# A change to a kernel

A Trainium2 kernel in Tile. Each change is traced through the code before it is run; then its result is given, and at the end why.

## The inputs

From the reference program:

~~~python
D_MODEL = 2048
BATCH = 1
SEQ = 256
DEPTH = 2
DEC_BATCH = 1
DEC_SEQ = 32
PAST_LEN = 256
CHUNK = 64
Q_BLOCK = 128
N_MIXERS = 2
N_RG = (DEPTH + 1) // 2
N_ATTN = DEPTH // 2
D_RNN = D_MODEL
RG_BLOCKS = 16
RG_BLK = D_RNN // RG_BLOCKS
RG_CONV_W = 4
RG_C = 8.0
N_HEADS = 8
HEAD_DIM = D_MODEL // (2 * N_HEADS)
D_ATT = 2 * N_HEADS * HEAD_DIM
D_FF = 5632
FFN_CONV_W = 3
EPS = 1e-6
NEG_INF = -1e30
kernel_name = "hybrid_rglru_diffattn_convffn_stream_step"
_drawn_inputs = setup_inputs
def setup_inputs(seed: int = 0) -> dict:
    key = jax.random.key(seed)
    ks = jax.random.split(key, 32)
    f32 = jnp.float32
    nrm = lambda k, shape, s: jax.random.normal(k, shape, f32) * s
    u_lam = jax.random.uniform(ks[13], (N_RG, D_RNN), f32, minval=0.9, maxval=0.999)
    return {
        "x_prompt": nrm(ks[0], (BATCH, SEQ, D_MODEL), 1.0),
        "x_sample": nrm(ks[1], (DEC_BATCH, DEC_SEQ, D_MODEL), 1.0),
        "state_rglru_conv": nrm(ks[2], (N_RG, DEC_BATCH, RG_CONV_W - 1, D_RNN), 1.0),
        "state_rglru_h": nrm(ks[3], (N_RG, DEC_BATCH, D_RNN), 0.5),
        "cache_attn_k": nrm(ks[4], (N_ATTN, DEC_BATCH, PAST_LEN, 2 * N_HEADS, HEAD_DIM), 1.0),
        "cache_attn_v": nrm(ks[5], (N_ATTN, DEC_BATCH, PAST_LEN, N_HEADS, 2 * HEAD_DIM), 1.0),
        "state_ffn_conv": nrm(ks[6], (DEPTH, DEC_BATCH, FFN_CONV_W - 1, 2 * D_FF), 1.0),
        "rg_norm": 1.0 + nrm(ks[7], (N_RG, D_MODEL), 0.02),
        "rg_w_in": nrm(ks[8], (N_RG, D_MODEL, 2 * D_RNN), D_MODEL ** -0.5),
        "rg_conv_w": nrm(ks[9], (N_RG, RG_CONV_W, D_RNN), RG_CONV_W ** -0.5),
        "rg_conv_b": nrm(ks[10], (N_RG, D_RNN), 0.01),
        "rg_gate_w": nrm(ks[11], (N_RG, RG_BLOCKS, RG_BLK, 2 * RG_BLK), RG_BLK ** -0.5),
        "rg_gate_b": nrm(ks[12], (N_RG, RG_BLOCKS, 2 * RG_BLK), 0.01),
        "rg_log_lambda": jnp.log(u_lam) - jnp.log1p(-u_lam),
        "rg_w_out": nrm(ks[14], (N_RG, D_RNN, D_MODEL), D_RNN ** -0.5),
        "at_norm": 1.0 + nrm(ks[15], (N_ATTN, D_MODEL), 0.02),
        "at_w_qkv": nrm(ks[16], (N_ATTN, D_MODEL, 3 * D_ATT), D_MODEL ** -0.5),
        "at_lambda": nrm(ks[17], (N_ATTN, 4, HEAD_DIM), 0.1),
        "at_subln": 1.0 + nrm(ks[18], (N_ATTN, 2 * HEAD_DIM), 0.02),
        "at_w_out": nrm(ks[19], (N_ATTN, D_ATT, D_MODEL), D_ATT ** -0.5),
        "ffn_norm": 1.0 + nrm(ks[20], (DEPTH, D_MODEL), 0.02),
        "ffn_w_up": nrm(ks[21], (DEPTH, D_MODEL, 2 * D_FF), D_MODEL ** -0.5),
        "ffn_conv_w": nrm(ks[22], (DEPTH, FFN_CONV_W, 2 * D_FF), FFN_CONV_W ** -0.5),
        "ffn_conv_b": nrm(ks[23], (DEPTH, 2 * D_FF), 0.01),
        "ffn_w_down": nrm(ks[24], (DEPTH, D_FF, D_MODEL), D_FF ** -0.5),
        "final_norm": 1.0 + nrm(ks[25], (D_MODEL,), 0.02),
    }
def setup_inputs(seed=0):
    import zlib
    import numpy as np
    out = dict(_drawn_inputs(seed))
    spreads = {}
    factors = {'rg_gate_b': 8.0,
     'at_norm': 2.732,
     'at_subln': 5.736,
     'ffn_conv_b': 4.666,
     'final_norm': 2.722}
    for name, (base, spread) in spreads.items():
        noise = np.random.default_rng([zlib.crc32(name.encode()), seed]).standard_normal(out[name].shape)
        drawn = base * np.exp(spread * noise) if base else spread * noise
        out[name] = __import__('jax').numpy.asarray(drawn.astype(out[name].dtype))
    for name, factor in factors.items():
        out[name] = (out[name] * factor).astype(out[name].dtype)
    return out
~~~

## The kernel

This version passes the check below.

~~~python
import math
from contextlib import ExitStack
import numpy as np
import concourse.bacc as bacc
import concourse.bass as bass
import concourse.tile as tile
from concourse import bass_utils, mybir
from concourse.masks import make_identity
F32 = mybir.dt.float32
F32R = mybir.dt.float32r
I32 = mybir.dt.int32
AF = mybir.ActivationFunctionType
OP = mybir.AluOpType
AX = mybir.AxisListType
P = 128
D = 2048
NS, NP = 32, 256
T = NS + NP
KC = D // P
DFF = 5632
NF = DFF // P
HALF = NF // 2
NH = 8
EPS = 1e-6
NEG = -1e30
LAM0 = 0.8 - 0.6 * math.exp(-0.3 * 1)
SCALE = 128.0 ** -0.5
REC_W = 296
REC_N = 292
REC_P = 36
UP_W = 292
UP_N = 290
UP_P = 34
RG_COLS = {}
FF_COLS = {}
def _cols(table, parts):
    off = 0
    for name, n in parts:
        table[name] = (off, n)
        off += n
    return off
N_RG = _cols(RG_COLS, [("norm", KC), ("cw", 4 * KC), ("cb", KC), ("gb", 2 * KC), ("ll", KC),
                       ("h0", KC), ("hist", 3 * KC), ("an", KC), ("sub", 2), ("fin", KC)])
N_FF = _cols(FF_COLS, [("n0", KC), ("n1", KC)]
             + [(f"{k}{l}", n * 2 * NF) for l in range(2) for k, n in (("w", 3), ("b", 1), ("h", 2))])
class Stream:
    def __init__(self):
        self.units = []
        self.pending = []
        self.done = set()
        self.seq = 0
    def at(self, due, fn):
        self.pending.append((due, self.seq, fn))
        self.seq += 1
    def chain(self, base, *stages):
        if stages:
            lag, fn = stages[0]
            def run():
                fn()
                self.chain(base, *stages[1:])
            self.at(base + lag, run)
    def run_due(self, now):
        while True:
            ready = [e for e in self.pending if e[0] <= now]
            if not ready:
                return
            e = min(ready, key=lambda a: (a[0], a[1]))
            self.pending.remove(e)
            e[2]()
    def force(self, keys):
        while any(k not in self.done for k in keys):
            e = min(self.pending, key=lambda a: (a[0], a[1]))
            self.pending.remove(e)
            e[2]()
def trunk(ctx, tc, d, prefetch=5, ahead=3):
    nc = tc.nc
    S = Stream()
    const = ctx.enter_context(tc.tile_pool(name="const", bufs=1))
    main = ctx.enter_context(tc.tile_pool(name="main", bufs=1))
    wpool = ctx.enter_context(tc.tile_pool(name="wpool", bufs=4))
    com = ctx.enter_context(tc.tile_pool(name="com", bufs=2))
    pacc = ctx.enter_context(tc.tile_pool(name="pacc", bufs=4, space=bass.MemoryType.PSUM))
    psS = ctx.enter_context(tc.tile_pool(name="psS", bufs=1, space=bass.MemoryType.PSUM))
    psA = ctx.enter_context(tc.tile_pool(name="psA", bufs=2, space=bass.MemoryType.PSUM))
    xx = [main.tile([P, 2 * T], F32, tag=f"x{c}", name=f"x{c}") for c in range(KC // 2)]
    x = [xx[c // 2][:, (c % 2) * T:(c % 2 + 1) * T] for c in range(KC)]
    xh = [main.tile([P, T], F32R, tag=f"xh{c}", name=f"xh{c}") for c in range(KC)]
    xl = [main.tile([P, T], F32R, tag=f"xl{c}", name=f"xl{c}") for c in range(KC)]
    Hh = [main.tile([P, T], F32R, tag=f"Hh{c}", name=f"Hh{c}") for c in range(KC)]
    Hl = [main.tile([P, T], F32R, tag=f"Hl{c}", name=f"Hl{c}") for c in range(KC)]
    crg = const.tile([P, N_RG], F32, tag="crg", name="crg")
    cff = const.tile([P, N_FF], F32, tag="cff", name="cff")
    ones = const.tile([P, P], F32, tag="ones", name="ones")
    ident = const.tile([P, P], F32, tag="ident", name="ident")
    lam = const.tile([P, 4], F32, tag="lam", name="lam")
    spc = const.tile([P, 5, KC], F32, tag="spc", name="spc")
    subc = const.tile([P, 2], F32, tag="subc", name="subc")
    st_conv = const.tile([P, KC, 2, 3], F32, tag="st_conv", name="st_conv")
    st_h = const.tile([P, KC, 2], F32, tag="st_h", name="st_h")
    st_ff = const.tile([P, 2 * NF, 2, 2], F32, tag="st_ff", name="st_ff")
    def rg(name, i, n=1):
        o = RG_COLS[name][0] + i
        return crg[:, o:o + n]
    def ff(name, i, n=1):
        o = FF_COLS[name][0] + i
        return cff[:, o:o + n]
    def r32(t):
        return t.bitcast(F32)
    def split(hi, lo, src):
        nc.scalar.activation(hi, src, AF.Copy)
        nc.vector.tensor_sub(lo, src, r32(hi))
    def norm_hi(c, gcol):
        nc.scalar.activation(xh[c], x[c], AF.Copy, scale=gcol)
    def norm_lo(c, gcol, key):
        nc.vector.scalar_tensor_tensor(xl[c], x[c], gcol, r32(xh[c]), op0=OP.mult, op1=OP.subtract)
        S.done.add((key, c))
    acc_box = {}
    def norm_sq(c, odd=False):
        sq = com.tile([P, T], F32, tag="sq", name="sq", bufs=4)
        nc.scalar.activation(sq, x[c], AF.Square)
        if c == 0:
            acc_box["a"] = com.tile([P, T], F32, tag="ssq", name="ssq", bufs=1)
            nc.gpsimd.tensor_copy(acc_box["a"], sq)
        elif odd:
            if c == 1:
                acc_box["b"] = rgp.tile([P, T], F32, tag="t", name="ssq1", bufs=4)
                nc.vector.tensor_copy(acc_box["b"], sq)
            else:
                nc.vector.tensor_add(acc_box["b"], acc_box["b"], sq)
        elif c == KC - 1:
            acc_box["b"] = sq
        else:
            nc.gpsimd.tensor_add(acc_box["a"], acc_box["a"], sq)
    def rsqrt_steps(total, n, tag):
        v = com.tile([P, T], F32, tag="nv", name="nv", bufs=1)
        z = com.tile([P, T], F32, tag="nz", name="nz", bufs=1)
        y = com.tile([P, T], F32, tag=tag, name=tag, bufs=1)
        def guess():
            nc.vector.tensor_scalar(v, total, 1.0 / n, EPS, op0=OP.mult, op1=OP.add)
            nc.vector.tensor_scalar(y.bitcast(I32), v.bitcast(I32), -0.5, float(0x5F3759DF),
                                    op0=OP.mult, op1=OP.add)
        def cubic():
            nc.vector.tensor_mul(z, y, y)
            nc.vector.tensor_mul(z, z, v)
            nc.vector.scalar_tensor_tensor(z, z, -10.0 / 3.0, z, op0=OP.add, op1=OP.mult)
            nc.vector.scalar_tensor_tensor(y, z, 5.0, y, op0=OP.add, op1=OP.mult)
        def newton():
            nc.vector.tensor_mul(z, y, y)
            nc.vector.scalar_tensor_tensor(z, z, -0.5 * (3.0 / 8.0) ** 3, v, op0=OP.mult, op1=OP.mult)
            nc.vector.scalar_tensor_tensor(y, z, 1.5 * 3.0 / 8.0, y, op0=OP.add, op1=OP.mult)
        return y, guess, cubic, newton
    rb_box = {}
    def norm_row(key):
        ps = psA.tile([P, 512], F32, tag="A", name="ssq_ps")
        nc.tensor.matmul(ps[:, :T], ones, acc_box["a"], start=True, stop=False)
        nc.tensor.matmul(ps[:, :T], ones, acc_box["b"], start=False, stop=True)
        rb_box["r"], *steps = rsqrt_steps(ps[:, :T], D, "rb")
        for f in steps:
            f()
        S.done.add((key, "r"))
    def evac_scaled(dst, ps, key):
        S.force([(key, "r")])
        nc.vector.tensor_mul(dst, ps, rb_box["r"][:, :ps.shape[-1]])
    def tile_units(src, m, k0, cuts, hi, lo, need, done, bank=None):
        st = {"ps": None, "bank": bank}
        out = []
        n = sum(cuts)
        a = 0
        for w in cuts:
            ks = list(range(a, a + w))
            out.append(dict(src=src[m, :, (k0 + a) * P:(k0 + a + w) * P], ks=ks, hi=hi, lo=lo, st=st,
                            first=a == 0, last=a + w == n, need=[need(k) for k in ks], done=done,
                            pre=None))
            a += w
        return out
    def phase(tiles, group):
        out = []
        head, rest = tiles[:group], tiles[group:]
        for i in range(max(len(t) for t in head)):
            for t in head:
                if i < len(t):
                    out.append(t[i])
        for t in rest:
            out += t
        S.units += out
        return out
    def residual_done(m, gcol, key, final, late=0):
        def done(i, ps):
            def s1():
                nc.vector.tensor_add(x[m], x[m], ps[:, :T])
                if final is None:
                    return
                if final:
                    norm_sq(m)
                    nc.scalar.activation(x[m], x[m], AF.Copy, scale=gcol)
                    S.done.add((key, m))
                    return
                if late == 0:
                    s2()
                else:
                    S.at(i + 1 + late, s2)
            def s2():
                norm_hi(m, gcol)
                norm_sq(m)
                S.at(i + 2 + late, lambda: norm_lo(m, gcol, key))
            S.at(i + 1, s1)
            if final is not None and m == KC - 1:
                S.at(i + 3, lambda: norm_row(key))
        return done
    rgp_cm = tc.tile_pool(name="rgp", bufs=2)
    rgp = rgp_cm.__enter__()
    pools = {"rg": (rgp_cm, rgp)}
    recbuf = [rgp.tile([P, REC_W], F32, tag=f"rec{i}", name=f"rec{i}", bufs=1) for i in range(2)]
    lamb = rgp.tile([P, 4, P], F32, tag="lamb", name="lamb", bufs=1)
    rgs = {}
    gws = {}
    def gate_weights_load(n):
        raw = rgp.tile([P, 256], F32, tag="gwr", name="gwr")
        nc.sync.dma_start(raw, d["w_gate"][n])
        gws[n] = raw
    def gate_weights_split(n):
        hi = rgp.tile([P, 256], F32R, tag="gwh", name="gwh")
        lo = rgp.tile([P, 256], F32R, tag="gwl", name="gwl")
        split(hi, lo, gws[n])
        gws[n] = (hi, lo)
    def rec_done(n):
        def done(i, ps):
            buf = recbuf[n % 2]
            e = rgs[n] = {}
            k = n % 2
            def s1():
                gate_weights_load(n)
                nc.gpsimd.tensor_copy(buf[:, 0:3], rg("hist", 3 * n, 3))
                S.force([("n0", "r")])
                rb = rb_box["r"]
                nc.vector.tensor_mul(buf[:, 3:35], ps[:, 0:NS], rb[:, 0:NS])
                nc.vector.tensor_mul(buf[:, 39:295], ps[:, NS:T], rb[:, NS:T])
                e["xc"] = rgp.tile([P, REC_N], F32, tag="xc", name="xc", bufs=4)
                nc.scalar.activation(e["xc"], buf[:, 0:REC_N], AF.Identity,
                                     scale=rg("cw", n), bias=rg("cb", n))
                nc.gpsimd.tensor_copy(st_conv[:, n, 0, :], buf[:, 292:295])
                nc.gpsimd.tensor_copy(st_conv[:, n, 1, :], buf[:, 32:35])
            def s2():
                for t in range(1, 4):
                    nc.vector.scalar_tensor_tensor(e["xc"], buf[:, t:t + REC_N], rg("cw", t * KC + n),
                                                   e["xc"], op0=OP.mult, op1=OP.add)
            def s3():
                e["h"] = rgp.tile([P, REC_N], F32R, tag="xch", name="xch")
                nc.scalar.activation(e["h"], e["xc"], AF.Copy)
                gate_weights_split(n)
            def s4():
                e["l"] = rgp.tile([P, REC_N], F32R, tag="xcl", name="xcl")
                nc.vector.tensor_sub(e["l"], e["xc"], r32(e["h"]))
            def s6():
                if k == 0:
                    gp = psS.tile([P, 2, 512], F32, tag="S", name="gate_ps")
                    e["gp"] = [gp[:, j, :REC_N] for j in range(2)]
                else:
                    e["gp"] = [psA.tile([P, 512], F32, tag="A", name="gate_ps")[:, :REC_N] for j in range(2)]
                wh, wl = gws[n]
                for j in range(2):
                    c0 = j * P
                    o = e["gp"][j]
                    nc.tensor.matmul(o, wh[:, c0:c0 + P], e["h"], start=True, stop=False)
                    nc.tensor.matmul(o, wh[:, c0:c0 + P], e["l"], start=False, stop=False)
                    nc.tensor.matmul(o, wl[:, c0:c0 + P], e["h"], start=False, stop=True)
            def s7():
                gp = e["gp"]
                r = rgp.tile([P, REC_N], F32, tag="r", name="r", bufs=2)
                e["i"] = rgp.tile([P, REC_N], F32, tag="ip", name="ip", bufs=4)
                nc.scalar.activation(r, gp[0], AF.Sigmoid, bias=rg("gb", 2 * n))
                nc.scalar.activation(e["i"], gp[1], AF.Sigmoid, bias=rg("gb", 2 * n + 1))
                e["t"] = rgp.tile([P, REC_N], F32, tag="t", name="t", bufs=4)
                nc.scalar.activation(e["t"], r, AF.Tanh, scale=spc[:, 0, n:n + 1])
                e["q"] = rgp.tile([P, REC_N], F32, tag="q", name="q", bufs=2)
                nc.scalar.activation(e["q"], e["t"], AF.Copy, bias=1.0)
                nc.gpsimd.tensor_mul(e["i"], e["i"], e["xc"])
            def s8():
                nc.vector.reciprocal(e["q"], e["q"])
                nc.gpsimd.tensor_mul(e["i"], e["i"], e["q"])
            def s9():
                e["a"] = rgp.tile([P, REC_N], F32, tag="a", name="a", bufs=4)
                nc.scalar.activation(e["a"], e["q"], AF.Copy, scale=2.0, bias=-1.0)
            w = (1, 2, 1, 1)[n] if n < 4 else 0
            stages = [(1, s1), (2, s2), (3, s3), (4, s4)]
            stages += [(t + w, f) for t, f in ((6, s6), (7, s7), (8, s8), (9, s9))]
            if k == 1:
                def s10():
                    for q in (n - 1, n):
                        u = rgs[q]
                        nc.scalar.activation(u["t"], u["t"], AF.Sqrt, scale=4.0)
                        nc.gpsimd.tensor_mul(u["i"], u["i"], u["t"])
                def s11(q):
                    def f():
                        u = rgs[q]
                        u["hs"] = rgp.tile([P, T], F32, tag="hs", name="hs", bufs=4)
                        nc.vector.tensor_tensor_scan(u["hs"][:, 0:NS], u["a"][:, 0:NS], u["i"][:, 0:NS],
                                                     rg("h0", q), op0=OP.mult, op1=OP.add)
                        nc.vector.tensor_tensor_scan(u["hs"][:, NS:T], u["a"][:, REC_P:REC_N],
                                                     u["i"][:, REC_P:REC_N], 0.0,
                                                     op0=OP.mult, op1=OP.add)
                        nc.gpsimd.tensor_copy(st_h[:, q, :], u["hs"][:, NS - 1:T:NP])
                        S.done.add(("hs", q))
                    return f
                stages += [(10 + w, s10), (11 + w, s11(n - 1)), (12 + w, s11(n))]
            S.chain(i + (1 if n < 2 else 0), *stages)
        return done
    def gate_done(n):
        def done(i, ps):
            e = {}
            k = n % 2
            def s1():
                e["y"] = rgp.tile([P, T], F32, tag="y", name="y", bufs=4)
                evac_scaled(e["y"], ps[:, :T], "n0")
            def s2():
                nc.scalar.activation(e["y"], e["y"], AF.Gelu_apprx_tanh)
            def s3():
                nc.gpsimd.tensor_mul(e["y"], e["y"], rgs[n]["hs"])
            def s4():
                nc.scalar.activation(Hh[n], e["y"], AF.Copy)
            def s5():
                nc.vector.tensor_sub(Hl[n], e["y"], r32(Hh[n]))
                S.done.add(("H0", n))
            w = 0 if k else 2
            S.at(i + 1, s1)
            S.at(i + 2 + w, s2)
            due = [i + 3 + w]
            def poll():
                if ("hs", n) in S.done:
                    s3()
                    S.chain(due[0], (1, s4), (2, s5))
                else:
                    due[0] += 1
                    S.at(due[0], poll)
            S.at(due[0], poll)
        return done
    ffx = {}
    def up_done(l, half, j, branch, pair):
        def done(i, ps):
            f = branch * NF + half * HALF + j
            key = f"n{2 * l + 1}"
            def s1():
                buf = pair.setdefault(("buf", branch), ffx["buf"][ffx["n"] % 3])
                ffx["n"] += 1
                nc.gpsimd.tensor_copy(buf[:, 0:2], ff(f"h{l}", 2 * f, 2))
                S.force([(key, "r")])
                rb = rb_box["r"]
                nc.vector.tensor_mul(buf[:, 2:34], ps[:, 0:NS], rb[:, 0:NS])
                nc.vector.tensor_mul(buf[:, 36:292], ps[:, NS:T], rb[:, NS:T])
                c = pair[branch] = ffx["pool"].tile([P, UP_N], F32, tag=f"c{branch}", name="c")
                nc.scalar.activation(c, buf[:, 0:UP_N], AF.Identity,
                                     scale=ff(f"w{l}", f), bias=ff(f"b{l}", f))
                nc.gpsimd.tensor_copy(st_ff[:, f, 0, :], buf[:, 290:292])
                nc.gpsimd.tensor_copy(st_ff[:, f, 1, :], buf[:, 32:34])
            def s2():
                c, buf = pair[branch], pair[("buf", branch)]
                for t in range(1, 3):
                    nc.vector.scalar_tensor_tensor(c, buf[:, t:t + UP_N], ff(f"w{l}", t * 2 * NF + f), c,
                                                   op0=OP.mult, op1=OP.add)
            def s3():
                nc.scalar.activation(pair[0], pair[0], AF.Gelu_apprx_tanh)
            def s3b():
                h = pair["h"] = ffx["pool"].tile([P, T], F32, tag="h", name="h")
                g, u = pair[0], pair[1]
                nc.vector.tensor_mul(h[:, 0:NS], g[:, 0:NS], u[:, 0:NS])
                nc.vector.tensor_mul(h[:, NS:T], g[:, UP_P:UP_N], u[:, UP_P:UP_N])
                nc.scalar.activation(ffx["h"][j], h, AF.Copy)
            def s4():
                nc.vector.tensor_sub(ffx["l"][j], pair["h"], r32(ffx["h"][j]))
                S.done.add((("up", l, half), j))
            if branch == 0:
                S.chain(i, (1, s1), (2, s2), (3, s3))
            else:
                S.chain(i, (1, s1), (2, s2), (3, s3b), (4, s4))
        return done
    at = {}
    def head_cache_load(h):
        p = at["pool"]
        kr = p.tile([P, 2, NP], F32, tag="kr", name="kr", bufs=1)
        vr = p.tile([P, 2, NP], F32, tag="vr", name="vr", bufs=1)
        nc.sync.dma_start(kr, d["cache_k"][h])
        nc.sync.dma_start(vr, d["cache_v"][h])
        at[("cr", h)] = (kr, vr)
    def head_cache_split(h, nm):
        p = at["pool"]
        w = T if nm == "k" else NP
        hi = p.tile([P, 2, w], F32R, tag=f"c{nm}h", name="ch", bufs=1)
        lo = p.tile([P, 2, w], F32R, tag=f"c{nm}l", name="cl", bufs=1)
        split(hi[:, :, 0:NP], lo[:, :, 0:NP], at[("cr", h)][nm == "v"])
        at[("c" + nm, h)] = (hi, lo)
    def qk_done(h, which, j):
        def done(i, ps):
            e = {}
            def s1():
                if which == "q" and j == 0:
                    head_cache_load(h)
                p = at["pool"]
                e["f"] = p.tile([P, T], F32, tag="qkf", name="qkf", bufs=3)
                evac_scaled(e["f"], ps[:, :T], "n2")
                e["h"] = p.tile([P, T], F32R, tag=f"{which}h{j}", name="qkh", bufs=1)
                nc.scalar.activation(e["h"], e["f"], AF.Copy)
            def s2():
                p = at["pool"]
                e["l"] = p.tile([P, T], F32R, tag=f"{which}l{j}", name="qkl", bufs=1)
                nc.vector.tensor_sub(e["l"], e["f"], r32(e["h"]))
                at[(which, h, j)] = (e["h"], e["l"])
                if which == "k":
                    ckh, ckl = at[("ck", h)]
                    nc.scalar.activation(ckh[:, j, NP:T], e["f"][:, 0:NS], AF.Copy)
                    nc.vector.tensor_sub(ckl[:, j, NP:T], e["f"][:, 0:NS], r32(ckh)[:, j, NP:T])
                if which == "q" and j == 1:
                    head_cache_split(h, "k")
            S.chain(i, (1, s1), (2, s2))
            if which == "k":
                S.at(i + 3, lambda: nc.sync.dma_start(d["o_k"][2 * h + j], e["f"]))
                if j == 1:
                    lags = (5, 6, 8, 11, 12) if h < NH - 1 else (4, 5, 6, 8, 9)
                    S.chain(i, *[(t, lambda f=f: f(h)) for t, f in
                                 zip(lags, (scores, softmax, combine, probs_t, probs_lo))])
                    S.at(i + 3, lambda: head_cache_split(h, "v"))
        return done
    def mm3(o, a, b, start=True, stop=True):
        (ah, al), (bh, bl) = a, b
        nc.tensor.matmul(o, ah, bh, start=start, stop=False)
        nc.tensor.matmul(o, ah, bl, start=False, stop=False)
        nc.tensor.matmul(o, al, bh, start=False, stop=stop)
    def cut(pair, *sl):
        return tuple(t[sl] for t in pair)
    def scores(h):
        al = slice(None)
        sp = psS.tile([P, 2, 512], F32, tag="S", name="sc_ps")
        at[("sp", h)] = sp
        at[("ss", h)] = []
        for j in range(2):
            q, k = at[("q", h, j)], at[("k", h, j)]
            mm3(sp[:, j, 0:128], cut(q, al, slice(32, 160)), cut(k, al, slice(32, 160)))
            mm3(sp[:, j, 128:384], cut(q, al, slice(160, 288)), cut(k, al, slice(32, 288)))
            ss = psA.tile([P, 512], F32, tag="A", name="ss_ps")
            ck = cut(at[("ck", h)], al, j)
            mm3(ss[:, 0:T], cut(q, al, slice(0, 128)), ck)
            at[("ss", h)].append(ss)
        nc.vector.memset(sp[0:64, :, 64:128], NEG)
        nc.vector.memset(sp[0:64, :, 320:384], NEG)
    def softmax(h):
        p = at["pool"]
        sp, ss = at[("sp", h)], at[("ss", h)]
        mx = p.tile([P, 6], F32, tag="mx", name="mx")
        sm = p.tile([P, 6], F32, tag="sm", name="sm")
        mxs = p.tile([P, 2], F32, tag="mxs", name="mxs")
        sms = p.tile([P, 2], F32, tag="sms", name="sms")
        nc.vector.tensor_reduce(mx[:, 0:2], sp[:, :, 0:128], axis=AX.X, op=OP.max)
        nc.vector.tensor_reduce(mx[:, 2:4], sp[:, :, 128:384], axis=AX.X, op=OP.max)
        nc.vector.tensor_scalar(mx[:, 0:4], mx[:, 0:4], -SCALE, None, op0=OP.mult)
        for j in range(2):
            nc.vector.tensor_reduce(mxs[0:NS, j:j + 1], ss[j][0:NS, 0:T], axis=AX.X, op=OP.max)
        nc.vector.tensor_scalar(mxs[0:NS], mxs[0:NS], -SCALE, None, op0=OP.mult)
        pp = p.tile([P, 2, 384], F32, tag="pp", name="pp", bufs=1)
        pps = p.tile([P, 2, T], F32, tag="pps", name="pps", bufs=1)
        for b, (lo, hi) in enumerate(((0, 128), (128, 384))):
            for j in range(2):
                c = 2 * b + j
                nc.scalar.activation(pp[:, j, lo:hi], sp[:, j, lo:hi], AF.Exp, scale=SCALE,
                                     bias=mx[:, c:c + 1], accum_out=sm[:, c:c + 1])
        for j in range(2):
            nc.scalar.activation(pps[0:NS, j, :], ss[j][0:NS, 0:T], AF.Exp, scale=SCALE,
                                 bias=mxs[0:NS, j:j + 1], accum_out=sms[0:NS, j:j + 1])
        at[("p", h)] = (pp, pps, sm, sms)
    def combine(h):
        pp, pps, sm, sms = at[("p", h)]
        nc.vector.reciprocal(sm[:, 0:4], sm[:, 0:4])
        nc.vector.reciprocal(sms[0:NS], sms[0:NS])
        for c in (1, 3):
            nc.vector.tensor_scalar(sm[:, c:c + 1], sm[:, c:c + 1], lam[:, 3:4], None, op0=OP.mult)
        nc.vector.tensor_scalar(sms[0:NS, 1:2], sms[0:NS, 1:2], lam[0:NS, 3:4], None, op0=OP.mult)
        for b, (lo, hi) in enumerate(((0, 128), (128, 384))):
            nc.vector.tensor_scalar(pp[:, 0, lo:hi], pp[:, 0, lo:hi], sm[:, 2 * b:2 * b + 1], None,
                                    op0=OP.mult)
            nc.vector.scalar_tensor_tensor(pp[:, 0, lo:hi], pp[:, 1, lo:hi], sm[:, 2 * b + 1:2 * b + 2],
                                           pp[:, 0, lo:hi], op0=OP.mult, op1=OP.add)
        nc.vector.tensor_scalar(pps[0:NS, 0, :], pps[0:NS, 0, :], sms[0:NS, 0:1], None, op0=OP.mult)
        nc.vector.scalar_tensor_tensor(pps[0:NS, 0, :], pps[0:NS, 1, :], sms[0:NS, 1:2],
                                       pps[0:NS, 0, :], op0=OP.mult, op1=OP.add)
    def probs_t(h):
        p = at["pool"]
        pp, pps = at[("p", h)][:2]
        tp = psA.tile([P, 512], F32, tag="A", name="pt_ps")
        for b in range(2):
            nc.tensor.transpose(tp[:, 32 * b:32 * b + 32], pps[0:NS, 0, 128 * b:128 * b + 128],
                                ident[0:NS, 0:NS])
        for b in range(3):
            nc.tensor.transpose(tp[:, 64 + 128 * b:192 + 128 * b], pp[:, 0, 128 * b:128 * b + 128], ident)
        nc.tensor.transpose(tp[0:NS, 448:480], pps[0:NS, 0, 256:288], ident[0:NS, 0:NS])
        hi = p.tile([P, 384], F32R, tag="pth", name="pth", bufs=1)
        lo = p.tile([P, 384], F32R, tag="ptl", name="ptl", bufs=1)
        sm = p.tile([P, 3, 2, NS], F32R, tag="pts", name="pts", bufs=1)
        two = tp[:, 0:64].rearrange("p (b t) -> p b t", b=2)
        nc.scalar.activation(hi, tp[:, 64:448], AF.Copy)
        nc.scalar.activation(sm[:, 0:2, 0, :], two, AF.Copy)
        nc.scalar.activation(sm[0:NS, 2, 0, :], tp[0:NS, 448:480], AF.Copy)
        at[("pt", h)] = (hi, lo, sm, two, tp)
    def probs_lo(h):
        hi, lo, sm, two, tp = at[("pt", h)]
        nc.vector.tensor_sub(lo, tp[:, 64:448], r32(hi))
        nc.vector.tensor_sub(sm[:, 0:2, 1, :], two, r32(sm)[:, 0:2, 0, :])
        nc.vector.tensor_sub(sm[0:NS, 2, 1, :], tp[0:NS, 448:480], r32(sm)[0:NS, 2, 0, :])
        S.done.add(("pt", h))
    def v_done(h, e_):
        def done(i, ps):
            def s1():
                f = at["pool"].tile([P, T], F32, tag="vf", name="vf")
                evac_scaled(f, ps[:, :T], "n2")
                at[("vf", h, e_)] = f
            def s2():
                p = at["pool"]
                tp = psS.tile([P, 2, 512], F32, tag="S", name="vt_ps")
                for z in range(2):
                    f = at[("vf", h, z)]
                    nc.tensor.transpose(tp[:, 0, 128 * z:128 * z + 128], f[:, 32:160], ident)
                    nc.tensor.transpose(tp[:, 0, 256 + 128 * z:384 + 128 * z], f[:, 160:288], ident)
                    nc.tensor.transpose(tp[0:NS, 1, 128 * z:128 * z + 128], f[:, 0:32], ident)
                vh, vl = (p.tile([P, 512], F32R, tag="vp" + z, name="vp", bufs=1) for z in "hl")
                sh, sl = (p.tile([P, 256], F32R, tag="vs" + z, name="vs", bufs=1) for z in "hl")
                nc.scalar.activation(vh, tp[:, 0, :], AF.Copy)
                nc.scalar.activation(sh[0:NS], tp[0:NS, 1, 0:256], AF.Copy)
                nc.vector.tensor_sub(vl, tp[:, 0, :], r32(vh))
                nc.vector.tensor_sub(sl[0:NS], tp[0:NS, 1, 0:256], r32(sh)[0:NS])
                at[("v", h)] = (vh, vl)
                at[("vs", h)] = (sh, sl)
            S.at(i + 1, s1)
            S.at(i + 3, lambda: nc.sync.dma_start(d["o_v"][2 * h + e_], at[("vf", h, e_)]))
            if e_ == 1:
                lags = (4, 9, 11) if h < NH - 1 else (2, 6, 7)
                S.chain(i, (lags[0], s2), (lags[1], lambda: av(h)), (lags[2], lambda: subln(h, i + lags[2])))
        return done
    def av(h):
        S.force([("pt", h)])
        p = at["pool"]
        pt = at[("pt", h)][:2]
        sm = at[("pt", h)][2]
        cv = at[("cv", h)]
        al = slice(None)
        at[("o", h)] = []
        sqs = []
        for e_ in range(2):
            c = slice(128 * e_, 128 * e_ + 128)
            o = psA.tile([P, 512], F32, tag="A", name="o_ps")
            v0 = cut(at[("v", h)], al, slice(128 * e_, 128 * e_ + 128))
            v1 = cut(at[("v", h)], al, slice(256 + 128 * e_, 384 + 128 * e_))
            vs = cut(at[("vs", h)], slice(0, NS), c)
            for b, (vh, vl) in enumerate((cut(cv, al, 0, c), cut(cv, al, 1, c), vs)):
                k = NS if b == 2 else P
                one = (vl, sm[0:k, b, 0, :], o[:, 0:32])
                both = (vh, sm[0:k, b].rearrange("p z t -> p (z t)"), o[:, 0:64])
                for n, (w, m, out) in enumerate((both, one) if b == 0 else (one, both)):
                    nc.tensor.matmul(out, w, m, start=b + n == 0, stop=b + n == 3)
            mm3(o[:, 64:320], v0, cut(pt, al, slice(0, 256)), stop=False)
            mm3(o[:, 192:320], v1, cut(pt, al, slice(256, 384)), start=False)
            os_ = p.tile([P, T], F32, tag="os", name="os")
            nc.scalar.activation(os_, o[:, 32:320], AF.Copy)
            nc.vector.tensor_add(os_[:, 0:NS], os_[:, 0:NS], o[:, 0:NS])
            at[("o", h)].append(os_)
        for e_ in range(2):
            sq = p.tile([P, T], F32, tag="osq", name="osq")
            nc.scalar.activation(sq, at[("o", h)][e_], AF.Square)
            sqs.append(sq)
        nc.gpsimd.tensor_add(sqs[0], sqs[0], sqs[1])
        at[("osq", h)] = sqs[0]
    def subln(h, now):
        ps = psA.tile([P, 512], F32, tag="A", name="osq_ps")
        nc.tensor.matmul(ps[:, :T], ones, at[("osq", h)], start=True, stop=True)
        r, *steps = rsqrt_steps(ps[:, :T], 256, "ro")
        def out():
            for e_ in range(2):
                nc.vector.scalar_tensor_tensor(at[("o", h)][e_], at[("o", h)][e_], subc[:, e_:e_ + 1], r,
                                               op0=OP.mult, op1=OP.mult)
                nc.scalar.activation(Hh[2 * h + e_], at[("o", h)][e_], AF.Copy)
        def out_lo():
            for e_ in range(2):
                c = 2 * h + e_
                nc.vector.tensor_sub(Hl[c], at[("o", h)][e_], r32(Hh[c]))
                S.done.add(("H1", c))
        steps += [out, out_lo]
        steps[0]()
        lags = (1, 2, 4, 5) if h < NH - 1 else (1, 2, 3, 4)
        S.chain(now, *zip(lags, steps[1:]))
    def need_of(key):
        return lambda k: (key, k)
    order = [("r", 0), ("r", 1), ("g", 0), ("g", 1), ("r", 2), ("r", 3)]
    for n in range(4, KC, 2):
        order += [("r", n), ("r", n + 1), ("g", n - 2), ("g", n - 1)]
    order += [("g", KC - 2), ("g", KC - 1)]
    tiles = [tile_units(d["w_in"], n + (KC if w == "r" else 0), 0, [8, 8] if n >= 2 else [2, 2, 4, 8],
                        xh, xl, need_of("n0"), rec_done(n) if w == "r" else gate_done(n))
             for w, n in order]
    phase(tiles, 4)
    def open_pool(name, old):
        def f():
            if old:
                cm = pools.pop(old)[0]
                cm.__exit__(None, None, None)
            cm = tc.tile_pool(name=name, bufs=2)
            pools[name] = (cm, cm.__enter__())
        return f
    phase([tile_units(d["w_rg_out"], m, 0, [8, 8], Hh, Hl, need_of("H0"),
                      residual_done(m, ff("n0", m), "n1", False)) for m in range(KC)], 4)
    def ffn(l, nkey_next, gnext, final, old):
        name = f"ffn{l}"
        def begin():
            open_pool(name, old)()
            p = pools[name][1]
            ffx["pool"] = p
            ffx["n"] = 0
            ffx["h"] = Hh + [p.tile([P, T], F32R, tag=f"Hh{c}", name="Hhx", bufs=1) for c in range(KC, HALF)]
            ffx["l"] = Hl + [p.tile([P, T], F32R, tag=f"Hl{c}", name="Hlx", bufs=1) for c in range(KC, HALF)]
            ffx["buf"] = [p.tile([P, UP_W], F32, tag=f"up{c}", name=f"up{c}", bufs=1) for c in range(3)]
            for b in ffx["buf"]:
                nc.gpsimd.memset(b[:, 34:36], 0.0)
        for half in range(2):
            tiles = []
            for j in range(HALF):
                pair = {}
                for br in range(2):
                    m = br * NF + half * HALF + j
                    tiles.append(tile_units(d[f"w_up{l}"], m, 0, [8, 8], xh, xl, need_of(f"n{2 * l + 1}"),
                                            up_done(l, half, j, br, pair)))
            us = phase(tiles, 4 if half == 0 else 1)
            if half == 0:
                us[0]["pre"] = begin
            hi, lo = LazyList(ffx, "h"), LazyList(ffx, "l")
            phase([tile_units(d[f"w_dn{l}"], m, half * HALF, [8, 7, 7], hi, lo, need_of(("up", l, half)),
                              residual_done(m, gnext(m), nkey_next, None if half == 0 else final))
                   for m in range(KC)], 4)
    class LazyList:
        def __init__(self, box, key):
            self.box, self.key = box, key
        def __getitem__(self, i):
            return self.box[self.key][i]
    ffn(0, "n2", lambda m: rg("an", m), False, "rg")
    def attn_begin():
        nc.scalar.dma_start(d["o_ffn0"], st_ff.rearrange("p f s r -> p (f s r)"))
        open_pool("attn", "ffn0")()
        at["pool"] = pools["attn"][1]
    tiles = []
    for h in range(NH):
        for w, base in (("q", 0), ("k", KC)):
            for j in range(2):
                tiles.append(tile_units(d["w_qkv"], base + 2 * h + j, 0, [8, 8], xh, xl, need_of("n2"),
                                        qk_done(h, w, j)))
        for e_ in range(2):
            tiles.append(tile_units(d["w_qkv"], 2 * KC + 2 * h + e_, 0, [8, 8], xh, xl, need_of("n2"),
                                    v_done(h, e_)))
    ua = phase(tiles, 4)
    ua[0]["pre"] = attn_begin
    phase([tile_units(d["w_at_out"], m, 0, [8, 4, 4] if m < 6 else [4, 4, 8] if m < 8 else [8, 8],
                      Hh, Hl, need_of("H1"),
                      residual_done(m, ff("n1", m), "n3", False, 5 + m if m < 6 else 0),
                      m - 4 if m in (4, 5) else None)
           for m in range(KC)], 6)
    ffn(1, "n4", lambda m: rg("fin", m), True, "attn")
    S.at(len(S.units) - 3 * KC + 8,
         lambda: nc.sync.dma_start(d["o_ffn1"], st_ff.rearrange("p f s r -> p (f s r)")))
    units = S.units
    def load(u, raw=None):
        n = len(u["ks"]) * P
        u["raw"] = raw or wpool.tile([P, 1024], F32, tag="wr", name="wr", bufs=4)
        nc.sync.dma_start(u["raw"][:, :n], u["src"])
    def cut_hi(u):
        n = len(u["ks"]) * P
        u["wh"] = wpool.tile([P, 1024], F32R, tag="wh", name="wh")
        nc.scalar.activation(u["wh"][:, :n], u["raw"][:, :n], AF.Copy)
    def cut_lo(u):
        n = len(u["ks"]) * P
        u["wl"] = wpool.tile([P, 1024], F32R, tag="wl", name="wl")
        nc.vector.tensor_sub(u["wl"][:, :n], u["raw"][:, :n], r32(u["wh"])[:, :n])
    def cutw(u):
        cut_hi(u)
        cut_lo(u)
    nc.vector.memset(ones, 1.0)
    for b in recbuf:
        nc.gpsimd.memset(b, 0.0)
    def load_x(a, b):
        for c in range(a, b):
            nc.sync.dma_start(x[c], d["x"][c // 2][:, (c % 2) * T:(c % 2 + 1) * T])
    def split_x(a, b):
        for c in range(a, b):
            norm_hi(c, rg("norm", c))
            norm_lo(c, rg("norm", c), "n0")
    def square_x(a, b):
        for c in range(a, b):
            norm_sq(c, odd=c % 2 == 1)
    def coef():
        l = rg("ll", 0, KC)
        o, e, s, s2, q = (spc[:, i, :] for i in range(5))
        nc.scalar.activation(e, l, AF.Abs)
        nc.scalar.activation(e, e, AF.Exp, scale=-1.0)
        nc.gpsimd.tensor_scalar(s, e, 2.0, None, op0=OP.add)
        nc.vector.reciprocal(s, s)
        nc.gpsimd.tensor_mul(s, s, e)
        nc.gpsimd.tensor_mul(s2, s, s)
        nc.gpsimd.memset(q, 1.0 / 17)
        for k in range(7, -1, -1):
            nc.gpsimd.tensor_mul(q, q, s2)
            nc.gpsimd.tensor_scalar(q, q, 1.0 / (2 * k + 1), None, op0=OP.add)
        nc.gpsimd.tensor_mul(q, q, s)
        nc.gpsimd.tensor_scalar(q, q, 8.0, None, op0=OP.mult)
        nc.gpsimd.tensor_scalar(o, l, -4.0, 0.0, op0=OP.mult, op1=OP.max)
        nc.gpsimd.tensor_add(o, o, q)
    nc.sync.dma_start(crg, d["p_rg"])
    for i in range(12):
        tag = "hs" if i < 4 else "y"
        load(units[i], rgp.tile([P, T], F32, tag=tag, name="w0", bufs=4) if i < 8 else None)
        if i in (0, 4, 8):
            load_x(i // 2, max(i, 2))
    load_x(8, KC)
    make_identity(nc, ident)
    cutw(units[0])
    split_x(0, 2)
    for u in units[1:4]:
        cutw(u)
    coef()
    def side_loads():
        nc.sync.dma_start(cff, d["p_ff"])
        nc.sync.dma_start(lamb, d["p_lam"].partition_broadcast(P))
    def lam_setup():
        pr = lamb[:, 0:4:2, :]
        nc.vector.tensor_mul(pr, lamb[:, 0:4:2, :], lamb[:, 1:4:2, :])
        nc.vector.tensor_reduce(lam[:, 0:2], pr, axis=AX.X, op=OP.add)
        nc.scalar.activation(lam[:, 0:2], lam[:, 0:2], AF.Exp)
        nc.vector.tensor_sub(lam[:, 2:3], lam[:, 1:2], lam[:, 0:1])
        nc.vector.tensor_scalar(lam[:, 3:4], lam[:, 2:3], -LAM0, None, op0=OP.add)
        nc.vector.tensor_scalar(subc, rg("sub", 0, 2), 1.0 - LAM0, None, op0=OP.mult)
    for t, c, n in ((1, 2, 2), (3, 4, 2), (5, 6, 2), (7, 8, 4), (8, 12, 4)):
        S.at(t, lambda c=c, n=n: split_x(c, c + n))
    for t, c, n in ((9, 0, 4), (10, 4, 4), (11, 8, 4), (12, 12, 4)):
        S.at(t, lambda c=c, n=n: square_x(c, c + n))
    S.at(14, lambda: norm_row("n0"))
    S.at(24, side_loads)
    S.at(40, lam_setup)
    def rg_states():
        nc.scalar.dma_start(d["o_conv"], st_conv.rearrange("p c s r -> p (c s r)"))
        nc.scalar.dma_start(d["o_h"], st_h.rearrange("p c s -> p (c s)"))
    S.at(72 + 14, rg_states)
    spare = {}
    dma_ptr, cut_ptr = 12, 4
    for i, u in enumerate(units):
        while dma_ptr < len(units) and dma_ptr <= i + prefetch:
            load(units[dma_ptr])
            dma_ptr += 1
        cuts = units[cut_ptr:i + ahead + 1]
        cut_ptr += len(cuts)
        for c in cuts:
            cut_hi(c)
        S.run_due(i)
        for c in cuts:
            cut_lo(c)
        if u["pre"]:
            u["pre"]()
        S.force(u["need"])
        if u["first"]:
            bank = u["st"]["bank"]
            if bank is None:
                u["st"]["ps"] = pacc.tile([P, 512], F32, tag="acc", name="acc")
            else:
                if bank == 0:
                    spare["ps"] = psS.tile([P, 2, 512], F32, tag="S", name="spare")
                u["st"]["ps"] = spare["ps"][:, bank, :]
        ps = u["st"]["ps"]
        nk = len(u["ks"])
        for z, k in enumerate(u["ks"]):
            o = ps[:, :T]
            wh, wl = u["wh"][:, z * P:(z + 1) * P], u["wl"][:, z * P:(z + 1) * P]
            h, lo = u["hi"][k], u["lo"][k]
            nc.tensor.matmul(o, wh, h, start=u["first"] and z == 0, stop=False)
            nc.tensor.matmul(o, wh, lo, start=False, stop=False)
            nc.tensor.matmul(o, wl, h, start=False, stop=u["last"] and z == nk - 1)
        if u["last"]:
            u["done"](i, ps)
    S.run_due(10 ** 9)
    rb = rb_box["r"]
    for c in range(KC):
        eng = nc.gpsimd if c in (1, 4, 7, 10, 13) else nc.vector
        eng.tensor_mul(x[c], x[c], rb)
        if c < 2:
            nc.sync.dma_start(d["y"][0][:, c * T:(c + 1) * T], x[c])
        elif c % 2:
            nc.sync.dma_start(d["y"][c // 2], xx[c // 2])
    for cm, _ in list(pools.values())[::-1]:
        cm.__exit__(None, None, None)
def build(arrays, outs):
    nc = bacc.Bacc("TRN2", target_bir_lowering=False, num_devices=1)
    d = {}
    for k, a in arrays.items():
        d[k] = nc.dram_tensor(k, a.shape, mybir.dt.from_np(a.dtype), kind="ExternalInput").ap()
    for k, s in outs.items():
        d[k] = nc.dram_tensor(k, s, F32, kind="ExternalOutput").ap()
    with tile.TileContext(nc) as tc, ExitStack() as ctx:
        with tc.manual_schedule():
            trunk(ctx, tc, d)
    nc.finalize()
    return nc
def vec(a):
    a = a.reshape(-1, a.shape[-1] // P, P)
    return a.transpose(2, 0, 1).reshape(P, -1)
def rows(a):
    a = a.reshape(a.shape[0], -1, P)
    return a.transpose(2, 1, 0).reshape(P, -1)
def weight(a):
    k, m = a.shape
    return np.ascontiguousarray(
        a.reshape(k // P, P, m // P, P).transpose(2, 1, 0, 3)).reshape(m // P, P, k)
def kernel(x_prompt, x_sample, state_rglru_conv, state_rglru_h, cache_attn_k, cache_attn_v,
           state_ffn_conv, rg_norm, rg_w_in, rg_conv_w, rg_conv_b, rg_gate_w, rg_gate_b,
           rg_log_lambda, rg_w_out, at_norm, at_w_qkv, at_lambda, at_subln, at_w_out,
           ffn_norm, ffn_w_up, ffn_conv_w, ffn_conv_b, ffn_w_down, final_norm):
    g = {k: np.asarray(v) for k, v in locals().items()}
    a = {}
    xt = np.concatenate([g["x_sample"][0], g["x_prompt"][0]], axis=0)
    a["x"] = np.ascontiguousarray(xt.T.reshape(KC // 2, 2, P, T).transpose(0, 2, 1, 3)).reshape(KC // 2, P, 2 * T)
    a["p_rg"] = np.ascontiguousarray(np.concatenate([
        vec(g["rg_norm"]), vec(g["rg_conv_w"][0]), vec(g["rg_conv_b"]),
        rows(g["rg_gate_b"][0].reshape(KC, 2, P).transpose(1, 0, 2).reshape(2, D)),
        vec(g["rg_log_lambda"]), vec(g["state_rglru_h"][0]), rows(g["state_rglru_conv"][0, 0]),
        vec(g["at_norm"]), vec(g["at_subln"]), vec(g["final_norm"][None])], axis=1))
    parts = [vec(g["ffn_norm"][0:1]), vec(g["ffn_norm"][1:2])]
    for l in range(2):
        parts += [vec(g["ffn_conv_w"][l]), vec(g["ffn_conv_b"][l:l + 1]), rows(g["state_ffn_conv"][l, 0])]
    a["p_ff"] = np.ascontiguousarray(np.concatenate(parts, axis=1))
    a["p_lam"] = np.ascontiguousarray(g["at_lambda"][0])
    a["w_gate"] = np.ascontiguousarray(g["rg_gate_w"][0])
    a["w_in"] = weight(g["rg_w_in"][0])
    a["w_rg_out"] = weight(g["rg_w_out"][0])
    a["w_qkv"] = weight(g["at_w_qkv"][0])
    a["w_at_out"] = weight(g["at_w_out"][0])
    for l in range(2):
        a[f"w_up{l}"] = weight(g["ffn_w_up"][l])
        a[f"w_dn{l}"] = weight(g["ffn_w_down"][l])
    a["cache_k"] = np.ascontiguousarray(
        g["cache_attn_k"][0, 0].reshape(NP, NH, 2, P).transpose(1, 3, 2, 0))
    a["cache_v"] = np.ascontiguousarray(
        g["cache_attn_v"][0, 0].reshape(2, P, NH, 256).transpose(2, 1, 0, 3))
    outs = {"y": (KC // 2, P, 2 * T), "o_conv": (P, KC * 6), "o_h": (P, KC * 2), "o_k": (2 * NH, P, T),
            "o_v": (2 * NH, P, T), "o_ffn0": (P, 8 * NF), "o_ffn1": (P, 8 * NF)}
    nc = build(a, outs)
    res = bass_utils.run_bass_kernel_spmd(nc, [a], core_ids=[0]).results[0]
    r = {k: np.asarray(res[k]) for k in outs}
    y = r["y"].reshape(KC // 2, P, 2, T).transpose(0, 2, 1, 3).reshape(D, T).T
    conv = r["o_conv"].reshape(P, KC, 2, 3).transpose(2, 3, 1, 0).reshape(2, 1, 1, 3, D)
    hst = r["o_h"].reshape(P, KC, 2).transpose(2, 1, 0).reshape(2, 1, 1, D)
    k = r["o_k"].reshape(D, T).T
    v = r["o_v"].reshape(D, T).T
    fc = np.stack([r[f"o_ffn{l}"].reshape(P, 2 * NF, 2, 2).transpose(2, 3, 1, 0).reshape(2, 2, 2 * DFF)
                   for l in range(2)])
    c = np.ascontiguousarray
    return (c(y[NS:][None]), c(y[:NS][None]),
            c(conv[0]), c(hst[1]), c(k[NS:].reshape(1, 1, NP, 2 * NH, P)),
            c(v[NS:].reshape(1, 1, NP, NH, 256)), c(fc[:, 0][:, None]),
            c(conv[1]), c(hst[0]), c(k[:NS].reshape(1, 1, NS, 2 * NH, P)),
            c(v[:NS].reshape(1, 1, NS, NH, 256)), c(fc[:, 1][:, None]))
~~~

## The check

Each version is built for the chip and then run in the instruction-level simulator with its race detector on. The run must end, and the outputs must be finite and agree with the reference within bounds. A version can fail by a data race, a semaphore race, a deadlock, NaN or inf, wrong values, a read of memory that it has not written, or a refusal by the build. The simulator fills memory that was never written with NaN and refuses most reads of bytes that still belong to an earlier tile. Tile gives a tile its slot at its first write; tiles of one tag take their slots in the order in which the code first writes them, while other ready work may be reordered; a deadlock over slots is found when the kernel is built. The race detector takes semaphore waits and drains, with what follows from them, as order. Queue order serves between TensorE's matmuls and transposes, except in the row-tile case below; on another engine it does not order a compute instruction's write after an earlier compute instruction's read, whatever the distance. It also counts as data races, when nothing orders them, two engines on one PSUM bank and 32-partition quadrant, reads included; two matmuls from different row tiles of one tiling mode into one bank and quadrant; and two Pool instructions in which different Q7 cores both read or both write the same 16 partitions, the cores being counted from each operand's start partition. A wait on an engine's compute instruction covers its earlier compute instructions. Most reads of SBUF or PSUM bytes last written under another tensor's name are refused, padding included.

## Change 1, to the kernel above

~~~diff
--- before.py
+++ after.py
@@ -383,11 +383,14 @@
         at[("cr", h)] = (kr, vr)
     def head_cache_split(h, nm):
         p = at["pool"]
-        w = T if nm == "k" else NP
-        hi = p.tile([P, 2, w], F32R, tag=f"c{nm}h", name="ch", bufs=1)
-        lo = p.tile([P, 2, w], F32R, tag=f"c{nm}l", name="cl", bufs=1)
-        split(hi[:, :, 0:NP], lo[:, :, 0:NP], at[("cr", h)][nm == "v"])
-        at[("c" + nm, h)] = (hi, lo)
+        if nm == "v":
+            cv = at[("cv", h)] = p.tile([P, 2, 2, NP], F32R, tag="cv", name="cv", bufs=1)
+            split(cv[:, :, 0, :], cv[:, :, 1, :], at[("cr", h)][1])
+            return
+        hi = p.tile([P, 2, T], F32R, tag="ckh", name="ch", bufs=1)
+        lo = p.tile([P, 2, T], F32R, tag="ckl", name="cl", bufs=1)
+        split(hi[:, :, 0:NP], lo[:, :, 0:NP], at[("cr", h)][0])
+        at[("ck", h)] = (hi, lo)
     def qk_done(h, which, j):
         def done(i, ps):
             e = {}
@@ -492,7 +495,7 @@
         nc.tensor.transpose(tp[0:NS, 448:480], pps[0:NS, 0, 256:288], ident[0:NS, 0:NS])
         hi = p.tile([P, 384], F32R, tag="pth", name="pth", bufs=1)
         lo = p.tile([P, 384], F32R, tag="ptl", name="ptl", bufs=1)
-        sm = p.tile([P, 3, 2, NS], F32R, tag="pts", name="pts", bufs=1)
+        sm = p.tile([P, 4, 2, NS], F32R, tag="pts", name="pts", bufs=1)
         two = tp[:, 0:64].rearrange("p (b t) -> p b t", b=2)
         nc.scalar.activation(hi, tp[:, 64:448], AF.Copy)
         nc.scalar.activation(sm[:, 0:2, 0, :], two, AF.Copy)
@@ -503,6 +506,7 @@
         nc.vector.tensor_sub(lo, tp[:, 64:448], r32(hi))
         nc.vector.tensor_sub(sm[:, 0:2, 1, :], two, r32(sm)[:, 0:2, 0, :])
         nc.vector.tensor_sub(sm[0:NS, 2, 1, :], tp[0:NS, 448:480], r32(sm)[0:NS, 2, 0, :])
+        nc.gpsimd.memset(r32(sm)[0:NS, 3], 0.0)
         S.done.add(("pt", h))
     def v_done(h, e_):
         def done(i, ps):
@@ -519,13 +523,13 @@
                     nc.tensor.transpose(tp[:, 0, 256 + 128 * z:384 + 128 * z], f[:, 160:288], ident)
                     nc.tensor.transpose(tp[0:NS, 1, 128 * z:128 * z + 128], f[:, 0:32], ident)
                 vh, vl = (p.tile([P, 512], F32R, tag="vp" + z, name="vp", bufs=1) for z in "hl")
-                sh, sl = (p.tile([P, 256], F32R, tag="vs" + z, name="vs", bufs=1) for z in "hl")
+                vs = p.tile([P, 512], F32R, tag="vs", name="vs", bufs=1)
                 nc.scalar.activation(vh, tp[:, 0, :], AF.Copy)
-                nc.scalar.activation(sh[0:NS], tp[0:NS, 1, 0:256], AF.Copy)
+                nc.scalar.activation(vs[0:NS, 0:256], tp[0:NS, 1, 0:256], AF.Copy)
                 nc.vector.tensor_sub(vl, tp[:, 0, :], r32(vh))
-                nc.vector.tensor_sub(sl[0:NS], tp[0:NS, 1, 0:256], r32(sh)[0:NS])
+                nc.vector.tensor_sub(vs[0:NS, 256:512], tp[0:NS, 1, 0:256], r32(vs)[0:NS, 0:256])
                 at[("v", h)] = (vh, vl)
-                at[("vs", h)] = (sh, sl)
+                at[("vs", h)] = vs
             S.at(i + 1, s1)
             S.at(i + 3, lambda: nc.sync.dma_start(d["o_v"][2 * h + e_], at[("vf", h, e_)]))
             if e_ == 1:
@@ -541,20 +545,26 @@
         al = slice(None)
         at[("o", h)] = []
         sqs = []
+        sp = psS.tile([P, 2, 512], F32, tag="S", name="os_ps")
+        for b in range(3):
+            k = NS if b == 2 else P
+            w = sm[0:k, b:b + 2].rearrange("p b z t -> p (b z t)")
+            m = at[("vs", h)][0:k] if b == 2 else cv[:, b].rearrange("p z e -> p (z e)")
+            nc.tensor.matmul(sp[:, 0, :], w, m, start=b == 0, stop=b == 2)
+        half = p.tile([P, 256], F32, tag="osh", name="osh", bufs=1)
+        nc.scalar.activation(half[0:64], sp[0:64, 0, 256:512], AF.Copy)
+        nc.vector.tensor_add(half[0:64], half[0:64], sp[0:64, 0, 0:256])
+        os_ps = []
         for e_ in range(2):
-            c = slice(128 * e_, 128 * e_ + 128)
             o = psA.tile([P, 512], F32, tag="A", name="o_ps")
             v0 = cut(at[("v", h)], al, slice(128 * e_, 128 * e_ + 128))
             v1 = cut(at[("v", h)], al, slice(256 + 128 * e_, 384 + 128 * e_))
-            vs = cut(at[("vs", h)], slice(0, NS), c)
-            for b, (vh, vl) in enumerate((cut(cv, al, 0, c), cut(cv, al, 1, c), vs)):
-                k = NS if b == 2 else P
-                one = (vl, sm[0:k, b, 0, :], o[:, 0:32])
-                both = (vh, sm[0:k, b].rearrange("p z t -> p (z t)"), o[:, 0:64])
-                for n, (w, m, out) in enumerate((both, one) if b == 0 else (one, both)):
-                    nc.tensor.matmul(out, w, m, start=b + n == 0, stop=b + n == 3)
             mm3(o[:, 64:320], v0, cut(pt, al, slice(0, 256)), stop=False)
             mm3(o[:, 192:320], v1, cut(pt, al, slice(256, 384)), start=False)
+            os_ps.append(o)
+        for e_ in range(2):
+            o = os_ps[e_]
+            nc.tensor.transpose(o[:, 0:64], half[0:64, 128 * e_:128 * e_ + 128], ident[0:64, 0:64])
             os_ = p.tile([P, T], F32, tag="os", name="os")
             nc.scalar.activation(os_, o[:, 32:320], AF.Copy)
             nc.vector.tensor_add(os_[:, 0:NS], os_[:, 0:NS], o[:, 0:NS])
~~~

### Trace

1. Hunks in order.
 - `head_cache_split`: the V cache becomes one tile `cv` [P,2,2,NP] (chunk, hi/lo, column), tag `cv`. The K path keeps `ckh`/`ckl`.
 - `probs_t`: `sm` (tag `pts`) grows from 3 to 4 blocks of [2,32].
 - `probs_lo`: a Pool memset of block 3, partitions 0:32, is added.
 - `v_done` s2: `sh`/`sl` become one `vs` [P,512].
 - `av`: a new PSUM tile `os_ps` with tag `S` in `psS` (bufs=1), three 128x512 matmuls, an SBUF tile `osh`, both `o` tiles held together, and two transposes into `o[:, 0:64]`.

2. Cache hunk. `split(cv[:, :, 0, :], cv[:, :, 1, :], at[("cr", h)][1])` writes the high half through ScalarE and the low half through VectorE. Each operand is [128,2,256], matching `vr`. All 1024 columns are written, so `cv[:, b]` as `p (z e)` is 512 written columns: vh, then vl. SBUF size is nearly the same as `cvh` plus `cvl`: both total 4096 bytes per partition.

3. `vs` hunk. Columns 0:256 and 256:512 are written on partitions 0:32. The b=2 matmul reads `at[("vs", h)][0:k]` with k=32, so nothing unwritten is read here.

4. Arithmetic of `av`. The stationary operand `sm[0:k, b:b+2]` flattens to 2·2·32 = 128 columns: block b hi, block b lo, block b+1 hi, block b+1 lo. Output rows 0:32 hold hi·V, rows 32:64 hold lo·V, and rows 64:128 are junk that nothing reads. One output is 512 fp32, exactly one 2 KiB bank. `half[0:64]` adds the vl columns to the vh columns. The transpose puts hi in `o[:, 0:32]` and lo in `o[:, 32:64]`, and the unchanged `os_` lines add the two. The values in the used rows are right, with lo·vl as an extra small term.

5. Does the transpose with its start disturb the prompt sums in the same bank? It comes after both `mm3` groups, so nothing accumulates later. The Trainium skill's PSUM page says `first_mm` clears bits and not data, so columns 64:320 keep their values. That closes it.

6. Are all stationary bytes written? For b=0, blocks 0 and 1 are written on all 128 partitions by `sm[:, 0:2, 0, :]` and `sm[:, 0:2, 1, :]`. For b=1, k=128, so the read is `sm[0:128, 1:3]`, which includes block 2 on partitions 32:128. The writers of block 2 are `sm[0:NS, 2, 0, :]` and `sm[0:NS, 2, 1, :]`, partitions 0:32 only. The memset covers only block 3, partitions 0:32. So 96 partitions of 64 columns are read with no write under this name. The results land only in junk rows, but the read itself is refused or is NaN. This would be met in the simulator at head 0.

7. For b=2, blocks 2 and 3 are read on 0:32. The memset writes block 3 before `S.done.add(("pt", h))`, and `av` begins with `S.force([("pt", h)])`. Those bytes are covered.

8. Slots of `psS`, tag `S`, one slot. Who else writes it? `scores`, the `vt_ps` tile in s2, and `spare`. Timing for a middle head, counting units from the start of the QKV phase: each head has 6 tiles of 2 units, 12 units. The last k unit is 12h+7 and the last v unit 12h+11. Lags (5,6,8,11,12) put scores at 12h+12 and softmax at 12h+13. s2 comes at 12h+15, `av` at 12h+20, and the next scores at 12h+24. The score tile is last read by softmax at 13, `vt_ps` is read out inside s2, and `os_ps` is read out inside `av`. The uses do not overlap for h < 7.

9. The last head, h=7. Its last k unit is 91 and its last v unit 95. Scores are at 95, softmax at 96, s2 at 95+2 = 97, `av` at 95+6 = 101, subln at 102. The w_at_out phase begins at unit 96 with group 6, and tiles 0 to 5 are interleaved: first pieces in units 96 to 101, second in 102 to 107, third in 108 to 113. Tile m=4 carries `m - 4` = 0 as bank, so at unit 100 `spare["ps"] = psS.tile([P, 2, 512], F32, tag="S", name="spare")` is made and written by that unit's matmuls. Tile m=5 uses bank 1 of it from unit 101.

10. Could `av(7)` run before unit 100 by `S.force`? Units 96 to 101 have `[8, 4, 4]` first pieces, needing H1 of k=0..7, which belong to heads 0 to 3 and are long done. No force pulls it in. `S.run_due(101)` runs it at the head of unit 101, after unit 100's matmuls.

11. At that moment `os_ps` needs the one `S` slot, held by `spare`. `spare` is released only after its last accessors: the third pieces of m=4 and m=5 at units 112 and 113, then the `residual_done` reads. Those matmuls come later in TensorE's order than the `os_ps` matmuls under `tc.manual_schedule()`.

12. Can reordering free it? Units 108 to 113 need H1 of k=12..15, and k=14,15 come from `subln(7)`, which reads `at[("osq", 7)]` produced by `av(7)`. The sums in `spare` thus need `Hh[14]` from the very `av` that waits for `spare`'s slot. The cycle is a data cycle: no order breaks it. Before the change `av` took no `S` tile, so `spare` stood alone after `vt_ps` at 97.

13. `psA`, two slots. Both `o` tiles are live together; the transpose-probabilities tile is last read in `probs_lo`, at 100 for h=7, before 101. `osq_ps` follows their evacuation, so this pool does not add a cycle.

14. Ranking. The slot cycle between `spare` and `os_ps` at head 7 is certain and is found when the kernel is built. The unwritten read of block 2 is also certain, but needs the simulator to run. Whether the builder objects to the fp32-view memset of an F32R tile is not shown by any printed line. The forecast is a deadlock over the single `S` slot, met before the unwritten read.

Verdict before the run: it deadlocks (chance of passing: 2 in 100).

### Result

The version deadlocked.

~~~text
DeadlockException: Deadlock detected!
Tile wr_18161 (needed by I-18162, InstDMACopy from kernel.py::676) is waiting for a slot of tag 'wr' (without tag= or offset=, a tile's tag is its name) of pool 'wpool' (bufs=4); all of that tag's slots are held by wr_17991, wr_18037, wr_18072, wr_18136.
Tile os_ps_18076 (needed by I-18077, InstMatmult from kernel.py::553) is waiting for a slot of tag 'S' of pool 'psS' (bufs=1); all of that tag's slots are held by spare_18047.
If the tiles on a line above must be live at the same time, raise bufs= for their tag or give some of them another tag.
  line 853, in kernel: nc = build(a, outs)
  line 806, in build: with tile.TileContext(nc) as tc, ExitStack() as ctx:
~~~

## Trying a fix

Steps 9 to 12 already found the reported deadlock: os_ps_18076 waits for the one slot of tag 'S' in psS, held by spare_18047, whose sums need av(7). The four held 'wr' slots stand behind it. Step 6 found the other fault mended here, the unwritten part of block 2.

~~~diff
--- before.py
+++ after.py
@@ -500,4 +500,6 @@
         nc.scalar.activation(hi, tp[:, 64:448], AF.Copy)
         nc.scalar.activation(sm[:, 0:2, 0, :], two, AF.Copy)
+        nc.scalar.activation(sm[:, 2:4, 0, :], two, AF.Copy)
+        nc.scalar.activation(sm[:, 2:4, 1, :], two, AF.Copy)
         nc.scalar.activation(sm[0:NS, 2, 0, :], tp[0:NS, 448:480], AF.Copy)
         at[("pt", h)] = (hi, lo, sm, two, tp)
@@ -507,5 +509,4 @@
         nc.vector.tensor_sub(sm[:, 0:2, 1, :], two, r32(sm)[:, 0:2, 0, :])
         nc.vector.tensor_sub(sm[0:NS, 2, 1, :], tp[0:NS, 448:480], r32(sm)[0:NS, 2, 0, :])
-        nc.gpsimd.memset(r32(sm)[0:NS, 3], 0.0)
         S.done.add(("pt", h))
     def v_done(h, e_):
@@ -546,13 +547,13 @@
         at[("o", h)] = []
         sqs = []
-        sp = psS.tile([P, 2, 512], F32, tag="S", name="os_ps")
+        sp = psA.tile([P, 512], F32, tag="A", name="os_ps")
         for b in range(3):
             k = NS if b == 2 else P
             w = sm[0:k, b:b + 2].rearrange("p b z t -> p (b z t)")
             m = at[("vs", h)][0:k] if b == 2 else cv[:, b].rearrange("p z e -> p (z e)")
-            nc.tensor.matmul(sp[:, 0, :], w, m, start=b == 0, stop=b == 2)
+            nc.tensor.matmul(sp, w, m, start=b == 0, stop=b == 2)
         half = p.tile([P, 256], F32, tag="osh", name="osh", bufs=1)
-        nc.scalar.activation(half[0:64], sp[0:64, 0, 256:512], AF.Copy)
-        nc.vector.tensor_add(half[0:64], half[0:64], sp[0:64, 0, 0:256])
+        nc.scalar.activation(half[0:64], sp[0:64, 256:512], AF.Copy)
+        nc.vector.tensor_add(half[0:64], half[0:64], sp[0:64, 0:256])
         os_ps = []
         for e_ in range(2):
~~~

os_ps takes a slot of tag 'A', where pt_ps is already read out; it is emptied into half before the second o tile needs a slot, so no cycle remains. Two copies fill blocks 2 and 3 on all partitions with finite values before the real block 2 lands on 0:32; the filler reaches only output rows 64:128, or zero-free rows nobody sums. The remaining risk is the 64-partition transpose, plus some 1.3 KB more SBUF per partition. Chance of passing: 77 in 100.

The patched version passed the check.

The run confirms that the patched version builds, ends and agrees with the reference in the simulator; it was not run on a chip. It cures both faults for the check, though the block 2 filler was not run alone. The filler reaches output rows 64:128 and no others, so the try's words about other rows describe nothing in the code. In every head the second `o_ps` now waits until `half` has read `os_ps`; by step 8's timing, heads 0 to 6 could keep tag `S`. The 1.3 KB and the 64-partition transpose come from change 1, not from the patch.

## Why change 1 failed

A tile that needs the only slot of a tag waits for the last use of the tile that holds it, so the holder's last use must not depend on the new tile's result. The rule follows from `bufs=1` and from tiles of one tag being first written in the code's order. In the first kernel `av` took no `S` tile, which protected `spare`.

The second fault has its own rule: for the check, every byte of a plain matmul's stationary operand must have been written, even where its products land in output rows that nothing reads. The first kernel sliced block 2 with `sm[0:k, b]` and k = 32, so it never read the other partitions.

On a chip. The build stops while the instructions are being ordered, so no program exists and nothing reaches a chip.

The trace in hindsight. Steps 9 to 12 decided it. Step 8's list of the users of tag `S` is incomplete: `rec_done` also writes a `gate_ps` tile with that tag, but in the first phase, so the verdict stands.

Step 12's "no order breaks it" holds because tiles of one tag are first written in the code's order: unit 100 comes before `av(7)` at 101.

Step 6's second fault was not reached by the first run, as the build stopped. The patched version lacks it: ScalarE copies write blocks 2 and 3 on all partitions before the real block 2 is laid over partitions 0:32. They also replace the memset, so the patched version does not test step 14's doubt about the fp32 view of an F32R tile.

To carry over. When a change takes a new tile from a one-slot tag, list every other user of that tag, including one in the next phase, and check in every trip, the last one included, whether the holder's final accessor depends on the new tile's result.
